# A change to a kernel

A Trainium2 kernel in Tile. Each change is traced through the code before it is run; then its result is given, and at the end why.

## The inputs

From the reference program:

~~~python
D_MODEL = 1024
BATCH = 1
SEQ = 512
DEPTH = 1
CTX_LEN = 256
GRID_W = 64
HY_WIDTH = 512
HY_BANDS = 16
HY_EMB = 2 * HY_BANDS + 1
HY_FILTER_ORDER = 64
HY_DECAY_TARGET = 1e-2
HY_DECAY_SHORT = 0.3
HY_DECAY_LONG = 1.5
RW_HEADS = 8
RW_HEAD = 64
RW_WIDTH = RW_HEADS * RW_HEAD
LORA_W = 64
LORA_A = 64
LORA_G = 128
RW_LN_EPS = 64e-5
SCAN_DIRECTIONS = (False, True)
HY_COLS = 3 * HY_WIDTH
RW_COLS = 3 * RW_WIDTH + LORA_W + LORA_A + LORA_G
GATE_COLS = 2 * D_MODEL
IN_COLS = HY_COLS + RW_COLS + GATE_COLS
RW_SPLITS = (RW_WIDTH, 2 * RW_WIDTH, 3 * RW_WIDTH, 3 * RW_WIDTH + LORA_W, 3 * RW_WIDTH + LORA_W + LORA_A)
STATE_LO = RW_WIDTH
STATE_HI = 3 * RW_WIDTH + LORA_W + LORA_A
N_EXPERTS = 16
D_EXPERT = 2048
EC_CAPACITY = 2
NORM_EPS = 1e-6
kernel_name = 'hyena_rwkv7_ec_moe_diffusion_block'
~~~

The reference program's inputs, by name, type and shape:

~~~text
x: float32 [1, 512, 1024]
c: float32 [1, 1024]
ctx: float32 [1, 256, 1024]
c_ctx: float32 [1024]
mod_w: float32 [1, 1024, 6144]
mod_b: float32 [1, 6144]
norm1_pre: float32 [1, 1024]
norm1_post: float32 [1, 1024]
norm2_pre: float32 [1, 1024]
norm2_post: float32 [1, 1024]
w_in: float32 [1, 1024, 5376]
hy_conv_w: float32 [1, 3, 1536]
hy_conv_b: float32 [1, 1536]
hy_ffn_w1: float32 [1, 33, 64]
hy_ffn_b1: float32 [1, 64]
hy_ffn_w2: float32 [1, 64, 64]
hy_ffn_b2: float32 [1, 64]
hy_ffn_w3: float32 [1, 64, 1024]
hy_freq: float32 [1, 64]
hy_bias: float32 [1, 512]
hy_proj: float32 [1, 512, 1024]
rw_mu: float32 [1, 2, 1792]
rw_w0: float32 [1, 2, 512]
rw_w_up: float32 [1, 2, 64, 512]
rw_a0: float32 [1, 2, 512]
rw_a_up: float32 [1, 2, 64, 512]
rw_g_up: float32 [1, 128, 512]
rw_k_k: float32 [1, 512]
rw_k_a: float32 [1, 512]
rw_r_k: float32 [1, 8, 64]
rw_ln_g: float32 [1, 512]
rw_ln_b: float32 [1, 512]
rw_proj: float32 [1, 512, 1024]
w_out: float32 [1, 1024, 1024]
router_w: float32 [1, 1024, 16]
exp_w1: float32 [1, 16, 1024, 2048]
exp_w3: float32 [1, 16, 1024, 2048]
exp_w2: float32 [1, 16, 2048, 1024]
~~~

## The kernel

This version passes the check below. Parts that the changes do not touch are left out, as marked.

~~~python
import math
from contextlib import ExitStack
import numpy as np
import concourse.bass as bass
import concourse.tile as tile
from concourse import mybir
F32 = mybir.dt.float32
F32R = mybir.dt.float32r
BF16 = mybir.dt.bfloat16
AF = mybir.ActivationFunctionType
ALU = mybir.AluOpType
AX = mybir.AxisListType
PSUM = bass.MemoryType.PSUM
P = 128
D = 1024
T = 512
CT = 256
S = T + CT
HYW = 512
HY = 1536
RW = 1792
NE = 16
CAP = 64
DF = 2048
KD = D // P
C = 64
NCH = S // C
NCC = CT // C
BASE = 16
NM0 = 4
NST = 1
# ... lines 32 to 35 left out
PJO = ((1, 0), (0, 1))
HPB = 300
NPW = 256
NRAW = 2
NW3 = 2
NGT = 3
EWS = ((0,), (0,), (0,))
NMW, NW2, NWH = 2, 5, 3
FW = 72 + 64 + 2 * HYW
# ... lines 45 to 52 stand in the diff
ROWSPLIT = 12
def row_places():
    at, place, t = 0, {}, 0
    for n, (name, k) in enumerate(ROWS):
        if n == ROWSPLIT:
            t, at = 1, 0
        place[name] = (t, at, k)
        at += k
    return place
PLACE = row_places()
def tables():
# ... lines 64 to 71 left out
    gt, ge = s[:, None] > t[None, :], s[:, None] >= t[None, :]
# ... lines 73 to 89 left out
    at, where, parts = 0, {}, []
# ... lines 91 to 95 left out
    tt = np.concatenate([np.arange(0, T, 2), np.arange(1, T, 2)])
# ... lines 97 to 115 left out
def laid_out(inputs):
    a = {n: np.asarray(v) for n, v in inputs.items()}
    out = {n: np.ascontiguousarray(a[n]) for n in _PLAIN}
    cols = np.zeros((2, P, P), np.float32)
    for name, (t, at, k) in PLACE.items():
        cols[t, at:at + k] = a[name].reshape(k, P)
    out["cols"] = np.ascontiguousarray(cols.transpose(2, 0, 1))
    fw = np.zeros((64, FW), np.float32)
    fw[:33, 0:64] = a["hy_ffn_w1"][0]
    for q, name in enumerate(("hy_freq", "hy_ffn_b1", "hy_ffn_b2")):
# ... lines 126 to 131 left out
    lay = lambda v, shape, order: np.ascontiguousarray(v.reshape(shape).transpose(order))
    out["w_in"] = lay(a["w_in"], (KD, P, -1, P), (2, 1, 0, 3))
    out["mod_w"] = lay(a["mod_w"], (2, 4, P, 24, 256), (3, 0, 2, 1, 4))
    for n in ("exp_w1", "exp_w3"):
# ... lines 136 to 148 stand in the diff
            return A.activation(out, in_, func, scale=scale, **kw)
        return A.activation(out, in_, func, bias=bias, scale=scale, **kw)
    def tt(e, out, a, b, op):
        e.tensor_tensor(out, a, b, op=op)
    def stt(out, a, s, b, op0, op1):
        V.scalar_tensor_tensor(out, a, s, b, op0=op0, op1=op1)
    def ts(e, out, a, s1, s2=None, op0=ALU.mult, op1=None):
        kw = {} if op1 is None else {"op1": op1}
        e.tensor_scalar(out, a, s1, s2, op0=op0, **kw)
    def parts(hi, lo, raw, e=V):
        act(hi, raw, AF.Copy)
        tt(e, lo, raw, hi, ALU.subtract)
    cp = ctx.enter_context(tc.tile_pool(name="const", bufs=1))
    raws = ctx.enter_context(tc.tile_pool(name="raw", bufs=NRAW))
    zl = cp.tile([P, P], BF16, name="zl")
    V.memset(zl, 0.0)
    def raw_tile(name):
        return raws.tile([P, 1024], F32, tag="raw", name=name)
# ... lines 167 to 173 left out
    cols = cp.tile([P, 2, P], F32, name="cols")
# ... lines 175 to 182 left out
    g_d = tc.dram_tile([16, P, T], F32, name="g_d")
    h_d = tc.dram_tile([4, P, KD, T // 4], F32, name="h_d")
# ... lines 185 to 189 left out
    w_in = I["w_in"]
    with ExitStack() as t1:
        ps = t1.enter_context(tc.tile_pool(name="ps", bufs=1, space=PSUM))
        def bank(tag, bufs, name):
            return ps.tile([P, 512], F32, tag=tag, bufs=bufs, name=name)
        def pmm(name):
            return bank("mm", 1, name)
        def pfl(name):
            return bank("fl", 1, name)
# ... lines 199 to 209 left out
        tp = tw.enter_context(tc.tile_pool(name="t1", bufs=1))
# ... lines 211 to 228 left out
        def taps(dst, pt, n, before, centre, after, bias=0.0):
# ... lines 230 to 237 left out
        sc = tp.tile([P, KD, 32], F32, name="sc")
        sg = tp.tile([P, T], F32, name="sg")
# ... lines 240 to 297 left out
        p1 = t1.enter_context(ExitStack())
# ... lines 299 to 423 left out
        with ExitStack() as e3:
            hp = e3.enter_context(tc.tile_pool(name="hy", bufs=1))
# ... lines 426 to 445 left out
                    kh = hp.tile([P, 4, P], F32, tag="t_", bufs=1, name=f"kh{i}{q}")
# ... lines 447 to 551 left out
            for f in range(4):
# ... lines 553 to 558 left out
                t_ = hp.tile([P, 2, HYW], F32, tag="t_", name=f"t_{f}")
# ... lines 560 to 565 left out
            for g in range(4):
# ... lines 567 to 573 left out
                act(yo, po[:, 0:256], AF.Copy)
# ... lines 575 to 578 left out
                act(z, z, AF.Copy, scale=col("hy_bias", g))
                stt(yy, yy, hinv[:, g:g + 1], z, ALU.mult, ALU.add)
                tt(V, yy, yy, u[:, g, :], ALU.mult)
                SY.dma_start(out=u_d[g], in_=yy)
# ... lines 583 to 614 stand in the diff
                SY.dma_start(out=x_d.rearrange("m a s t -> (m a s t)").rearrange("(p f) -> p f", p=P), in_=zx[:, 0:f])
            xfs = [rp.tile([P, 2, 2, 4, C], F32, name=f"xf{i}") for i in range(2)]
            for xf in xfs:
                G.memset(xf, 0.0)
            def blocks(dram, first, n, width=C):
                return bass.AP(dram.tensor, dram.offset + first * (width + 1) * width,
# ... lines 621 to 655 stand in the diff
                ap = ap.rearrange("p (a c t) -> p a c t", a=2, t=C)
# ... lines 657 to 692 stand in the diff
                    tt(G, flat(w1), flat(gs), flat(w1), ALU.subtract)
                    tt(G, F[:, 0:3, gi, 0], g3[:, 0:3, C - 1], gm[:, 1:4], ALU.add)
                    tt(G, F[:, 0:3, gi, 1], g3[:, 6:3:-1, C - 1], gm[:, 7:4:-1], ALU.add)
                    act(F[:, 0:3, gi, :], F[:, 0:3, gi, :], AF.Exp, scale=DECAY)
                    act(F[:, 3, gi, 0:1], g3[:, 3, C - 1:C], AF.Exp, scale=DECAY)
                    act(F[:, 3, gi, 1:2], gm[:, 4:5], AF.Exp, scale=DECAY)
                    if bt:
                        act(FE[:, gi, 0:1], gm[:, 0:1], AF.Exp, scale=DECAY)
                        act(FE[:, gi, 1:2], g3[:, 7, C - 1:C], AF.Exp, scale=DECAY)
                    b_ = bs[g].rearrange("p (a t) -> p a t", a=2)
                    if bt == 1:
# ... lines 704 to 723 stand in the diff
                        act(flat(ax), flat(ta), AF.Identity, bias=al, scale=be)
# ... lines 725 to 755 stand in the diff
                            tt(V, M[h][:, gi, d], pss[h][:, 4 * C * d:4 * C * d + 4 * C].rearrange("p (j t) -> p j t", t=C),
                               mask.rearrange("p (j t) -> p j t", j=1).to_broadcast([P, 4, C]), ALU.mult)
# ... lines 758 to 772 stand in the diff
                V.tensor_copy(rt_[F_], nb[F_])
                at = lambda t, o, *dims: bass.AP(t.tensor, t.offset + o, [[t.ap[0][0], 2 * n], *map(list, dims)])
                G.memset(rb, 0.0)
                G.memset(at(rb, 0, [BASE + 1, BASE]), 1.0)
                def contract(out_, sizes, x, y):
# ... lines 778 to 801 stand in the diff
                jx = lambda a, j: 3 - j if a else j
                for gi in range(2):
                    for a in range(2):
                        for h in range(2):
                            m0 = 2 * gi + h
                            src = bass.AP(x_d.tensor, x_d.offset + (2 * (m0 + a * 15 * 4) + a) * 33 * 32,
                                          [[32, 32], [(1 - 2 * a) * 8 * 33 * 32, 16], [1, 32]])
                            SY.dma_start(out=XX[R[h][a], gi].rearrange("p q j t -> p (q j) t"), in_=src)
                def each(fn):
                    for gi in range(2):
                        for j in range(4):
                            for h in range(2):
                                for a in range(2):
# ... lines 815 to 843 stand in the diff
                            r = R[h][a]
                            src = XX[r, gi, 1:3, ::-1] if a else XX[r, gi, 2:0:-1]
                            if h:
                                G.tensor_copy(XF[r, gi, :, :, FC[a]], src)
                            else:
                                act(XF[r, gi, :, :, FC[a]], src, AF.Copy)
# ... lines 850 to 856 stand in the diff
                        if h:
                            V.tensor_copy(XF[r, :, a, :, FC[1 - a]], p3(pz)[r])
                        else:
# ... lines 860 to 923 stand in the diff
                            tt(V, flat4(st), flat4(four(p3)), by4(F[:, j]), ALU.mult)
# ... lines 925 to 940 stand in the diff
                        y_ = bass.AP(y_.tensor, y_.offset + c0 * C, [[y_.ap[0][0], P], [T, 2], [(c1 - c0) * C, 2], [1, C]])
                        if bt == 1:
# ... lines 943 to 1020 stand in the diff
        tw.close()
    w2p = ctx.enter_context(tc.tile_pool(name="w2p", bufs=NW2, side="right"))
    slots, chunks = [w2p], [0]
    def wchunk(name):
# ... lines 1025 to 1027 left out
    t2 = ctx.enter_context(ExitStack())
    ps = t2.enter_context(tc.tile_pool(name="ps2", bufs=1, space=PSUM))
    def bank(tag, bufs, name):
        return ps.tile([P, 512], F32, tag=tag, bufs=bufs, name=name)
# ... lines 1032 to 1037 left out
    mp = t2.enter_context(tc.tile_pool(name="moe", bufs=1))
    xn = mp.tile([P, 4, D], F32, name="xn")
    sm = mp.tile([P, 4, 8], F32, name="sm")
    rt = mp.tile([P, KD, NE], F32, name="rt")
    x1_d = tc.dram_tile([4, P, D], F32, name="x1_d")
    EW = [[(V, G)[i] for i in x] for x in EWS]
    def halves(w, k, name, es):
        src = w.rearrange("(k p) f -> p k f", p=P)
# ... lines 1046 to 1048 left out
        for i in range(0, k, n):
            raw = raw_tile(f"w_{name}{i}").rearrange("p (k f) -> p k f", k=n)
# ... lines 1051 to 1059 left out
    with ExitStack() as e4:
# ... lines 1061 to 1064 left out
        with ExitStack() as e3:
            pj = e3.enter_context(tc.tile_pool(name="pj", bufs=1))
# ... lines 1067 to 1087 left out
                    gt = pj.tile([P, T], F32, tag="gt", bufs=NGT, name=f"gg{i}{q}")
# ... lines 1089 to 1101 left out
        V.tensor_reduce(out=rts, in_=rtm[:, 1].rearrange("p k e -> p e k"), axis=AX.X, op=ALU.add)
        all1 = op.tile([P, P], F32, name="all1")
        G.memset(all1, 1.0)
        pt = bank("tr", 2, "prt")
# ... lines 1106 to 1142 left out
    mp = t2.enter_context(tc.tile_pool(name="moe2", bufs=1))
# ... lines 1144 to 1151 left out
    V.tensor_reduce(out=sx[:, :, 0], in_=lg, axis=AX.X, op=ALU.max)
    tt(V, lg, lg, bc(sx[:, :, 0:1]), ALU.subtract)
    act(lg, lg, AF.Exp)
    V.tensor_reduce(out=sx[:, :, 1], in_=lg, axis=AX.X, op=ALU.add)
    V.reciprocal(sx[:, :, 2], sx[:, :, 1])
    tt(V, lg, lg, bc(sx[:, :, 2:3]), ALU.mult)
    pt = bank("tr", 2, "pta")
# ... lines 1159 to 1163 left out
    src = affT
    for r in range(CAP // 8):
        V.max(out=m8, in_=src)
        V.match_replace(out=work[r % 2], in_to_replace=m8, in_values=src, imm_value=-1.0)
        src = work[r % 2]
# ... lines 1169 to 1172 left out
    V.tensor_tensor_scan(posm, one, sel, 0.0, op0=ALU.mult, op1=ALU.add)
# ... lines 1174 to 1176 left out
    pt = bank("tr", 2, "ptp")
# ... lines 1178 to 1200 left out
        pb = bank("tr", 2, f"pbp{q}")
        mm(pb, sel, affT, start=True, stop=True)
        gb = mp.tile([P, T], F32, tag="gb", name=f"gb{q}")
        act(gb, pb, AF.Copy)
        pb = bank("tr", 2, f"pbq{q}")
        mm(pb, sel, posm, start=True, stop=True)
# ... lines 1207 to 1266 left out
        s_ = sm[:, n, :]
# ... lines 1268 to 1272 left out
        SY.dma_start(out=out[0, n * P:(n + 1) * P, :], in_=fo[n])
# ... lines 1274 to 1279 left out
    arrays, I = {}, {}
# ... lines 1281 to 1289 left out
~~~

## The check

Each version is built for the chip and then run in the instruction-level simulator with its race detector on. The run must end, and the outputs must be finite and agree with the reference within bounds. A version can fail by a data race, a semaphore race, a deadlock, NaN or inf, wrong values, a read of memory that it has not written, or a refusal by the build. The simulator fills memory that was never written with NaN and refuses most reads of bytes that still belong to an earlier tile. Tile gives a tile its slot at its first write; tiles of one tag take their slots in the order in which the code first writes them, while other ready work may be reordered; a deadlock over slots is found when the kernel is built.

## Change 1, to the kernel above

~~~diff
--- before.py
+++ after.py
@@ -45,8 +45,9 @@
 DECAY = -math.exp(-0.5) / 2.0
 EPS = 1e-6
 EPS_LN = 64e-5
-GRP, HOP = 0.65, 1.45
 NMS, NAR, NBK, NUV, NBT = (3, 2), 3, 1, 2, 2
+WORDS = {"k3": 3 * T}
+TWO = {}
 ROWS = [("c", 8), ("c_ctx", 8), ("norm1_pre", 8), ("rw_mu", 28), ("rw_w0", 8), ("rw_a0", 8), ("rw_k_k", 4),
         ("rw_k_a", 4), ("rw_r_k", 4), ("rw_ln_g", 4), ("rw_ln_b", 4), ("hy_bias", 4), ("norm2_pre", 8),
         ("hy_conv_w", 36), ("hy_conv_b", 12), ("mod_b", 48)]
@@ -136,13 +137,155 @@
         out[n] = lay(a[n], (NE, KD, P, 4, 512), (0, 3, 2, 1, 4))
     out["exp_w2"] = lay(a["exp_w2"], (NE, 4, 4, P, D), (0, 1, 3, 2, 4))
     return out
+class Plan:
+    def __init__(self, nc):
+        self.on, self.ops, self.open, self.nc = False, [], None, nc
+        self.last = {}
+    def engine(self, name):
+        real, plan = getattr(self.nc, name), self
+        class Proxy:
+            def __getattr__(self, what):
+                f = getattr(real, what)
+                if not plan.on:
+                    return f
+                return lambda *a, **k: plan.add(name, what, f, a, k)
+        return Proxy()
+    def cut(self):
+        self.open = None
+    @staticmethod
+    def region(ap):
+        lo, hi = 0, 0
+        for s, n in list(ap.ap)[1:]:
+            lo, hi = lo + min(0, s * (n - 1)), hi + max(0, s * (n - 1))
+        if str(ap.space).endswith(bass.MemoryType.DRAM):
+            return ap.tensor.name, 0, 1, 0, 1 << 40, True
+        w, n = ap.ap[0]
+        p, f = ap.offset // w, ap.offset % w
+        return ap.tensor.name, p, p + n, f + lo, f + hi + 1, False
+    def add(self, engine, what, f, a, k):
+        aps = [x for x in list(a) + list(k.values()) if isinstance(x, bass.AP) and hasattr(x.tensor, "name")]
+        out = k.get("out", a[0] if a else None)
+        outs = [out] + ([k["accum_out"]] if "accum_out" in k else [])
+        reads = [self.region(x) for x in aps if not any(x is o for o in outs)]
+        writes = [self.region(x) for x in outs]
+        if engine == "tensor":
+            writes = [(w[0], w[1], w[2], 0, 1 << 30, False) for w in writes]
+        n = lambda x: math.prod(m for _, m in list(x.ap)[1:])
+        size = n(k["in_"]) if what == "tensor_reduce" else n(out)
+        call = (f, a, k)
+        if engine == "tensor":
+            lhs = a[1]
+            rows, cols = lhs.ap[0][1], n(lhs)
+            single = lhs.dtype == F32R or what == "transpose"
+            if what == "transpose" or min(rows, cols) > 64 or single:
+                place, t = None, 0.2 if what == "transpose" else size * (0.00055 if single else 0.00175) + 0.02
+            else:
+                place, t = (lhs.offset // lhs.ap[0][0], out.offset // out.ap[0][0]), 0.116 * size / 64
+            if self.open is None:
+                self.open = dict(e=engine, calls=[], cost=0.15, small=[], lat=0.35, reads=[], writes=[])
+                self.ops.append(self.open)
+            o = self.open
+            o["calls"].append(call)
+            o["reads"] += reads
+            o["writes"] += writes
+            if place:
+                o["small"].append((place, max(t, 0.116)))
+            else:
+                o["cost"] += t
+            return None
+        self.open = None
+        if what == "dma_start":
+            src = k["in_"]
+            run = list(src.ap)[-1][1] * 4 if list(src.ap)[-1][0] == 1 else 4
+            size = math.prod(m for _, m in src.ap) * 4
+            cost, lat = 0.07, 2.2 + size / (180e3 if run >= 512 else 60e3)
+        elif engine == "gpsimd":
+            cost, lat = 0.1 + 0.0023 * size, 0.1
+        elif engine == "scalar":
+            cost, lat = 0.15 + 0.0009 * size, 0.15
+        else:
+            cost, lat = 0.07 + (0.0021 if what == "tensor_tensor_scan" else 0.00103) * size, 0.13
+        self.ops.append(dict(e=engine, calls=[call], cost=cost, lat=lat, reads=reads, writes=writes))
+        return None
+    def run(self, tc):
+        self.on, self.open = False, None
+        for o in self.ops:
+            if o.get("small"):
+                o["cost"] += sum(t for _, t in o["small"]) / min(4, len(set(p for p, _ in o["small"])))
+        ops, seen = self.ops, {}
+        hit = lambda x, y: x[1] < y[2] and y[1] < x[2] and x[3] < y[4] and y[3] < x[4]
+        for i, o in enumerate(ops):
+            o["i"], o["pred"], o["succ"] = i, {}, []
+            def after(j, full):
+                if j != i:
+                    o["pred"][j] = o["pred"].get(j, False) or full
+            for r in o["reads"]:
+                for j, w in seen.setdefault(r[0], ([], []))[0]:
+                    if hit(r, w):
+                        after(j, True)
+            for w in o["writes"]:
+                ws, rs = seen.setdefault(w[0], ([], []))
+                for j, x in rs:
+                    if hit(w, x):
+                        after(j, True)
+                if not w[5]:
+                    for j, x in ws:
+                        if hit(w, x):
+                            after(j, True)
+                inside = lambda x: w[1] <= x[1] and x[2] <= w[2] and w[3] <= x[3] and x[4] <= w[4] and not w[5]
+                ws[:] = [x for x in ws if not inside(x[1])]
+                rs[:] = [x for x in rs if not inside(x[1])]
+            for w in o["writes"]:
+                seen[w[0]][0].append((i, w))
+            for r in o["reads"]:
+                seen[r[0]][1].append((i, r))
+            for j in o["pred"]:
+                ops[j]["succ"].append(i)
+        for o in reversed(ops):
+            o["rank"] = o["cost"] + max((o["lat"] + ops[j]["rank"] for j in o["succ"]), default=0.0)
+        left = [len(o["pred"]) for o in ops]
+        ready = {}
+        for o in ops:
+            o["from"] = 0.0
+            if not o["pred"]:
+                ready.setdefault(o["e"], []).append(o)
+        free, order = {}, []
+        while any(ready.values()):
+            best = None
+            for e, rs in ready.items():
+                if rs:
+                    t = free.get(e, 0.0)
+                    o = min(rs, key=lambda o: (max(t, o["from"]), -o["rank"]))
+                    s = max(t, o["from"])
+                    if best is None or s < best[0]:
+                        best = (s, o)
+            s, o = best
+            ready[o["e"]].remove(o)
+            free[o["e"]] = s + o["cost"]
+            o["at"] = s
+            order.append(o)
+            for j in o["succ"]:
+                p = ops[j]
+                p["from"] = max(p["from"], s + o["cost"] + o["lat"])
+                left[j] -= 1
+                if not left[j]:
+                    ready.setdefault(p["e"], []).append(p)
+        self.span = max(free.values())
+        with tc.manual_schedule():
+            for o in order:
+                for f, a, k in o["calls"]:
+                    f(*a, **k)
+        self.ops = []
 def program(nc, tc, I, out, dbg=None):
     ctx = ExitStack()
-    V, G, A, TE, SY = nc.vector, nc.gpsimd, nc.scalar, nc.tensor, nc.sync
+    plan = Plan(nc)
+    V, G, A, TE, SY = (plan.engine(e) for e in ("vector", "gpsimd", "scalar", "tensor", "sync"))
+    cut = plan.cut
     def dump(name, ap):
         if dbg and name in dbg:
             SY.dma_start(out=dbg[name], in_=ap)
-    mm = TE.matmul
+    def mm(*a, **k):
+        return TE.matmul(*a, **k)
     def act(out, in_, func, bias=0.0, scale=1.0, accum=None):
         kw = {} if accum is None else {"accum_out": accum}
         if func == AF.Copy:
@@ -583,32 +726,33 @@
                 if dbg and "yhy" in dbg:
                     SY.dma_start(out=dbg["yhy"][:, g, :], in_=yy)
         p1.close()
-        def gates(i, q, h):
-            pt = pfl(f"pgate{q}{i}")
-            for n in range(4):
-                o = HY + RW + ((i + n) % 2) * D + ((i + n) // 2) * P
-                w = raw_tile(f"w_gate{q}{i + n}").rearrange("p (k f) -> p k f", k=KD)
-                SY.dma_start(out=w, in_=w_in[o // P])
-                for k in range(KD):
-                    mm(pt[:, P * n:P * n + P], w[:, k, :], h[:, k, :], start=k == 0, stop=k == KD - 1)
-                    if k % 4 == 3:
-                        yield 0.9, 0.0
-            t_ = fp.tile([P, T], F32, tag="stg", bufs=NST, name=f"gt{q}{i}")
-            act(t_, pt, AF.Tanh, scale=0.5)
-            SY.dma_start(out=g_d[i:i + 4, :, q * P:q * P + P].rearrange("n p t -> p n t"),
-                         in_=t_.rearrange("p (n t) -> p n t", n=4))
         we.close()
         with ExitStack() as e2:
-            fp = e2.enter_context(tc.tile_pool(name="fp", bufs=1, side="right"))
-            rq = e2.enter_context(tc.tile_pool(name="rq", bufs=1))
             rp = e2.enter_context(tc.tile_pool(name="rw", bufs=1))
             fwd_seq = list(range(NCH))
             bwd_seq = list(range(NCC - 1, -1, -1)) + list(range(NCH - 1, NCC - 1, -1))
             seqs = (fwd_seq, bwd_seq)
             HR = (slice(0, 64), slice(64, 128))
+            rings = {}
+            def turns(key, make, n):
+                r = rings.setdefault(key, [[], 0])
+                if len(r[0]) < n:
+                    r[0].append(make(f"{key}_{len(r[0])}"))
+                r[1] += 1
+                return r[0][(r[1] - 1) % n]
+            def buf(key, shape, n=1):
+                size = math.prod(shape[1:])
+                t = turns(key, lambda name: rp.tile([P, WORDS.get(key, size)], F32, name=name), TWO.get(key, n))[:, 0:size]
+                if len(shape) == 2:
+                    return t
+                d = "abcdef"[:len(shape) - 1]
+                return t.rearrange(f"p ({' '.join(d)}) -> p {' '.join(d)}", **dict(zip(d[1:], shape[2:])))
+            sbank = lambda key, n, name: turns("ps" + key, lambda name: bank(key, n, name), n)
+            smm = lambda name: sbank("mm", 1, name)
+            sfl = lambda name: sbank("fl", 1, name)
             N_d = [tc.dram_tile([32, C + 1, C], F32, name=f"N_d{n}") for n in range(2)]
             X_d = [tc.dram_tile([64, 2, 33, 32], F32, name=f"X_d{n}") for n in range(2)]
-            zx = rq.tile([P, 3 * T], F32, tag="k3", name="zx")
+            zx = buf("k3", [P, 3 * T])
             G.memset(zx, 0.0)
             for x_d in X_d:
                 f = x_d.shape[0] * 2 * 33 * 32 // P
@@ -621,35 +765,31 @@
                                [[BASE * (width + 1), n * width // BASE], [width, BASE], [1, BASE]])
             us = []
             for g in range(4):
-                ur = rq.tile([P, 2, 2, P], F32, tag="gs", name=f"ur{g}")
+                ur = buf("gs", [P, 2, 2, P])
                 A.dma_start(out=ur, in_=I["ups"][g])
                 u_ = rp.tile([P, 2, 2, P], F32R, name=f"us{g}")
                 act(u_, ur, AF.Copy)
                 for i in range(2):
                     tt(G, u_[HR[1 - i], i], ur[HR[1 - i], i], u_[HR[1 - i], i], ALU.subtract)
                 us.append(u_)
+            def gates(i, q, h):
+                pt = sfl(f"pgate{q}{i}")
+                for n in range(4):
+                    o = HY + RW + ((i + n) % 2) * D + ((i + n) // 2) * P
+                    w = turns("raw", raw_tile, NRAW).rearrange("p (k f) -> p k f", k=KD)
+                    SY.dma_start(out=w, in_=w_in[o // P])
+                    for k in range(KD):
+                        mm(pt[:, P * n:P * n + P], w[:, k, :], h[:, k, :], start=k == 0, stop=k == KD - 1)
+                        if k % 4 == 3:
+                            cut()
+                t_ = buf("stg", [P, T], NST)
+                act(t_, pt, AF.Tanh, scale=0.5)
+                SY.dma_start(out=g_d[i:i + 4, :, q * P:q * P + P].rearrange("n p t -> p n t"),
+                             in_=t_.rearrange("p (n t) -> p n t", n=4))
             bs = [rp.tile([P, T], F32, name=f"bs{g}") for g in range(4)]
             Y = [rp.tile([P, 2, T], F32, name=f"Y{i}") for i in range(2)]
             state = [None, None]
-            done, filled, levelled = set(), set(), set()
-            clock = [0.0]
-            def weave(streams):
-                at, wait, todo = [0.0] * len(streams), [None] * len(streams), list(range(len(streams)))
-                while todo:
-                    free = [i for i in todo if wait[i] is None or wait[i]()]
-                    i = next((i for i in free if at[i] <= clock[0]), None)
-                    if i is None:
-                        clock[0] = min(at[i] for i in free)
-                        continue
-                    wait[i] = None
-                    r = next(streams[i], False)
-                    if r is False:
-                        todo.remove(i)
-                    elif callable(r):
-                        wait[i] = r
-                    else:
-                        clock[0] += r[0]
-                        at[i] = clock[0] + r[1]
+            plan.on = True
             def both(ap, bt):
                 if bt == 0:
                     return ap.rearrange("p (a c t) -> p a c t", a=1, t=C).to_broadcast([P, 2, 4, C])
@@ -657,36 +797,36 @@
                 return ap if bt == 1 else ap[:, ::-1]
             def pieces(u):
                 sg, bt, nm = u["sg"], u["bt"], u["nm"]
-                W = 2 * C if bt else C
-                AR = u["AR"] = rp.tile([P, 2, 2, 4, W], F32, tag="AR", bufs=NAR, name=f"AR{nm}")
-                BK = u["BK"] = rp.tile([P, 2, 2, 4, 2, C], F32, tag="BK", bufs=NBK, name=f"BK{nm}")
-                F = u["F"] = rp.tile([P, 4, 2, 2], F32, tag="F", bufs=3, name=f"F{nm}")
-                FE = u["FE"] = rp.tile([P, 2, 2], F32, tag="FE", bufs=3, name=f"FE{nm}")
+                AA = u["AA"] = buf("AA", [P, 2, 2, 4, C], NAR)
+                AR = u["AR"] = buf("AR", [P, 2, 2, 4, C], NAR) if bt else None
+                BK = u["BK"] = buf("BK", [P, 2, 2, 4, 2, C], NBK)
+                F = u["F"] = buf("F", [P, 4, 2, 2], 3)
+                FE = u["FE"] = buf("FE", [P, 2, 2], 3)
                 n = T if bt else CT
                 b4 = lambda t: t.rearrange("p a (c t) -> p a c t", t=C)
                 for gi in range(2):
                     g = 2 * sg + gi
                     e = f"{nm}{gi}"
-                    k3 = rq.tile([P, 3, n], F32, tag="k3", name=f"k3{e}")
+                    k3 = buf("k3", [P, 3, n])
                     SY.dma_start(out=k3, in_=k3_d[g][:, :, CT:] if bt else k3_d[g][:, :, 0:CT])
-                    w1 = rq.tile([P, 2, CT], F32, tag="w1", name=f"w1{e}")
-                    ta = rq.tile([P, 2, CT], F32, tag="ta", name=f"ta{e}")
+                    w1 = buf("w1", [P, 2, CT])
+                    ta = buf("ta", [P, 2, CT])
                     for d in range(2):
                         part = 0 if bt == 0 else 1 + ((bt == 2) != (d == 1))
                         sl = slice(CT * part, CT * (part + 1))
-                        pus = pmm(f"pus{e}{d}")
+                        pus = smm(f"pus{e}{d}")
                         for i, dst in enumerate((w1, ta)):
                             pu = pus[:, CT * i:CT * (i + 1)]
                             mm(pu, us[g][:, i, d, :], lh[:, i, sl], start=True, stop=False)
                             mm(pu, us[g][HR[i], i, d, :], ll[HR[i], sl], start=False, stop=True)
                             b0 = 14 + 8 * i + 4 * d + g
                             act(dst[:, d], pu, AF.Tanh, bias=par[:, b0:b0 + 1], scale=0.5)
-                        yield 0.7, 2.0
+                        cut()
                     flat = lambda t: t.rearrange("p a t -> p (a t)")
                     ts(V, flat(w1), flat(w1), 1.0, None, ALU.add)
-                    gs = rq.tile([P, 2, CT], F32, tag="gs", name=f"gs{e}")
+                    gs = buf("gs", [P, 2, CT])
                     V.tensor_tensor_scan(flat(gs), K("cmask"), flat(w1), 0.0, op0=ALU.mult, op1=ALU.add)
-                    gm = rq.tile([P, 8], F32, tag="gm", bufs=2, name=f"gm{e}")
+                    gm = buf("gm", [P, 8], 2)
                     g3 = flat(gs).rearrange("p (c t) -> p c t", t=C)
                     V.tensor_copy(gm, g3[:, :, 31])
                     tt(V, g3, g3, gm.rearrange("p (c a) -> p c a", a=1).to_broadcast([P, 8, C]), ALU.subtract)
@@ -704,20 +844,20 @@
                         ts(V, b_, ta, par[:, 46 + g:47 + g], par[:, 50 + g:51 + g], ALU.mult, ALU.add)
                     elif bt == 2:
                         stt(b_[:, ::-1], ta, par[:, 46 + g:47 + g], b_[:, ::-1], ALU.mult, ALU.add)
-                    E1 = rq.tile([P, 2, CT], F32, tag="E1", name=f"E1{e}")
-                    E3 = rq.tile([P, 2, CT], F32, tag="E3", name=f"E3{e}")
+                    E1 = buf("E1", [P, 2, CT])
+                    E3 = buf("E3", [P, 2, CT])
                     xs_ = ((w1, gs, DECAY), (gs, w1, -DECAY))
                     for d, (x1, x2, sgn) in enumerate(xs_):
                         act(E1[:, d], x1[:, d], AF.Exp, scale=sgn)
                         act(E3[:, d], x2[:, d], AF.Exp, scale=-sgn)
-                    tt(V, AR[:, gi, :, :, 0:C], both(k3[:, 0], bt), b4(E1), ALU.mult)
+                    tt(V, AA[:, gi], both(k3[:, 0], bt), b4(E1), ALU.mult)
                     if bt:
-                        rz = rq.tile([P, T], F32, tag="rz", name=f"rz{e}")
+                        rz = buf("rz", [P, T])
                         SY.dma_start(out=rz, in_=cz_d[g][:, CT:])
-                        E2 = rq.tile([P, 2, CT], F32, tag="E1", name=f"E2{e}")
+                        E2 = buf("E1", [P, 2, CT])
                         for d, (x1, x2, sgn) in enumerate(xs_):
                             act(E2[:, d], x2[:, d], AF.Exp, scale=sgn)
-                        tt(G, AR[:, gi, :, :, C:], both(rz, bt), b4(E2), ALU.mult)
+                        tt(G, AR[:, gi], both(rz, bt), b4(E2), ALU.mult)
                     for s_ in range(2):
                         ax = gs if s_ == 0 else ta
                         be, al = par[:, 30 + 8 * s_ + g:31 + 8 * s_ + g], par[:, 34 + 8 * s_ + g:35 + 8 * s_ + g]
@@ -725,31 +865,31 @@
                         tt(V, flat(ax), flat(ax), flat(E3), ALU.mult)
                         tt(G if s_ else V, BK[:, gi, :, :, s_, :], b4(ax), both(k3[:, 1 + s_], bt), ALU.mult)
                     if bt == 2:
-                        kr = rq.tile([P, T], F32, tag="E3", name=f"kr{g}")
-                        vz = rq.tile([P, T], F32, tag="w1", name=f"vz{g}")
+                        kr = buf("E3", [P, T])
+                        vz = buf("w1", [P, T])
                         SY.dma_start(out=vz, in_=cz_d[8 + g][:, CT:])
                         for r, n3 in ((HR[0], 2), (HR[1], 1)):
                             tt(G, kr[r], k3[r, n3], rz[r], ALU.mult)
                         tt(V, bs[g], bs[g], kr, ALU.mult)
-                        pb = pmm(f"pbs{g}")
+                        pb = smm(f"pbs{g}")
                         mm(pb, K("bones"), bs[g], start=True, stop=True)
                         tt(V, bs[g], pb, vz, ALU.mult)
-                        yield 0.9, 0.0
+                        cut()
             at = lambda d, j: 3 - j if d else j
             def scores(u, part):
-                nm, AR, BK = u["nm"], u["AR"], u["BK"]
-                M = [rp.tile([P, 2, 2, 4, C], F32, tag=f"M{h}{part}", bufs=NMS[part], name=f"M{nm}{h}{part}") for h in range(2)]
+                nm, AR, BK = u["nm"], u["AR" if part else "AA"], u["BK"]
+                M = [buf(f"M{h}{part}", [P, 2, 2, 4, C], NMS[part]) for h in range(2)]
                 u["MA" if part == 0 else "MR"] = M
                 cols_ = slice(C * part, C * part + C)
                 for gi in range(2):
-                    pss = [bank("sc", 2, f"ps{nm}{gi}{part}{h}") for h in range(2)]
+                    pss = [sbank("sc", 2, f"ps{nm}{gi}{part}{h}") for h in range(2)]
                     for d in range(2):
                         for j in range(4):
                             o = C * (4 * d + j)
                             for r in HR:
                                 for h in range(2):
                                     bk = BK[HR[h], gi, d, at(d, j)].rearrange("p a t -> p (a t)")
-                                    mm(pss[h][r, o:o + C], bk[:, r], AR[HR[h], gi, d, at(d, j), cols_], start=True, stop=True)
+                                    mm(pss[h][r, o:o + C], bk[:, r], AR[HR[h], gi, d, at(d, j)], start=True, stop=True)
                     for h in range(2):
                         for d in range(2):
                             mask = K("maskb" if d else "maskf")[:, cols_]
@@ -758,15 +898,15 @@
                         if part == 0:
                             SY.dma_start(out=u["N_d"][2 * gi + h::4, 0:C].rearrange("m s t -> s m t"),
                                          in_=M[h][HR[h], gi].rearrange("p d j t -> p (d j) t"))
-                    yield 1.2, 1.0
+                    cut()
             def inverses(u):
                 n = 64
                 nm = u["nm"]
-                nb = rp.tile([P, BASE, BASE], F32, tag="nb", name=f"nb{nm}")
-                rb = rp.tile([P, BASE, BASE], F32, tag="rb", name=f"rb{nm}")
-                rt_ = rp.tile([P, BASE, BASE], F32, tag="rt", name=f"rt{nm}")
-                pr = rp.tile([P, 512], F32, tag="pr", name=f"pr{nm}")
-                pa = rp.tile([P, 64], F32, tag="pa", name=f"pa{nm}")
+                nb = buf("nb", [P, BASE, BASE])
+                rb = buf("rb", [P, BASE, BASE])
+                rt_ = buf("rt", [P, BASE, BASE])
+                pr = buf("pr", [P, 512])
+                pa = buf("pa", [P, 64])
                 SY.dma_start(out=nb, in_=blocks(u["N_d"], 0, 32))
                 F_, B_ = slice(0, n), slice(n, 2 * n)
                 V.tensor_copy(rt_[B_], nb[B_].rearrange("p a b -> p b a"))
@@ -778,24 +918,23 @@
                     p_ = pr[0:2 * n, 0:math.prod(sizes)].rearrange("p (a b c) -> p a b c", b=sizes[1], c=sizes[2])
                     tt(V, p_, x, y, ALU.mult)
                     V.tensor_reduce(out=out_, in_=p_, axis=AX.X, op=ALU.add)
-                with tc.high_priority(offset=HPB):
-                    for i in range(1, 4):
-                        contract(at(rb, 16 * i, [68, 4], [1, i]), (4, i, i),
-                                 at(rb, 0, [68, 4], [1, i], [16, i]), at(rt_, i, [68, 4], [0, i], [16, i]))
-                    for m, o in ((4, 0), (4, 136), (8, 0)):
-                        a_ = 8 * m if o else 0
-                        contract(at(pa, a_, [m, m], [1, m]), (m, m, m),
-                                 at(rt_, o + m, [1, m], [0, m], [16, m]), at(rb, o, [0, m], [1, m], [16, m]))
-                        contract(at(rb, o + 16 * m, [16, m], [1, m]), (m, m, m),
-                                 at(rb, o + 17 * m, [16, m], [0, m], [1, m]), at(pa, a_, [0, m], [1, m], [m, m]))
+                for i in range(1, 4):
+                    contract(at(rb, 16 * i, [68, 4], [1, i]), (4, i, i),
+                             at(rb, 0, [68, 4], [1, i], [16, i]), at(rt_, i, [68, 4], [0, i], [16, i]))
+                for m, o in ((4, 0), (4, 136), (8, 0)):
+                    a_ = 8 * m if o else 0
+                    contract(at(pa, a_, [m, m], [1, m]), (m, m, m),
+                             at(rt_, o + m, [1, m], [0, m], [16, m]), at(rb, o, [0, m], [1, m], [16, m]))
+                    contract(at(rb, o + 16 * m, [16, m], [1, m]), (m, m, m),
+                             at(rb, o + 17 * m, [16, m], [0, m], [1, m]), at(pa, a_, [0, m], [1, m], [m, m]))
                 V.tensor_copy(rt_, rb.rearrange("p a b -> p b a"))
                 SY.dma_start(out=blocks(u["X_d"], 0, 64, 32), in_=rb)
                 SY.dma_start(out=blocks(u["X_d"], 64, 64, 32), in_=rt_)
             def levels(u):
                 nm, M, x_d = u["nm"], u["MA"], u["X_d"]
-                XX = rp.tile([P, 2, 4, 4, 32], F32, tag="XX", name=f"X{nm}")
-                PP = rp.tile([P, 2, 2, 4, 32], F32, tag="PP", name=f"PP{nm}")
-                P2 = rp.tile([P, 2, 4, 32], F32, tag="P2", name=f"P2{nm}")
+                XX = buf("XX", [P, 2, 4, 4, 32])
+                PP = buf("PP", [P, 2, 2, 4, 32])
+                P2 = buf("P2", [P, 2, 4, 32])
                 XF = u["X"] = u["xf"]
                 R = [[slice(64 * h + 32 * a, 64 * h + 32 * a + 32) for a in range(2)] for h in range(2)]
                 FC = (slice(0, 32), slice(32, 64))
@@ -815,29 +954,29 @@
                                     fn(R[h][a], h, a, gi, j)
                 def m32(out_, lhs, rhs, r, c):
                     mm(out_, lhs, rhs, start=True, stop=True, tile_position=(r.start, c.start))
-                plv = lambda n: bank("lv", 1, f"lv{nm}{n}")
+                plv = lambda n: sbank("lv", 1, f"lv{nm}{n}")
                 p3 = lambda pt: pt[:, 0:CT].rearrange("p (g j t) -> p g j t", g=2, t=32)
                 p4 = lambda pt: pt.rearrange("p (i g j t) -> p i g j t", i=2, g=2, t=32)
                 pp = plv(0)
                 for i in range(2):
                     each(lambda r, h, a, g, j: m32(p4(pp)[r, i, g, jx(a, j)], M[h][r, g, a ^ i, j, FC[a]], XX[r, g, 3 * i, jx(a, j)], r, r))
-                yield 1.6, HOP
+                cut()
                 mk = K("p16").rearrange("p (i a t) -> p i a t", i=2, a=1).to_broadcast([P, 2, 8, 32])
                 tt(V, PP.rearrange("p i g j t -> p i (g j) t"), pp.rearrange("p (i c t) -> p i c t", i=2, t=32), mk, ALU.mult)
                 py = plv(1)
                 each(lambda r, h, a, g, j: m32(p3(py)[r, g, j], XX[r, g, 2, j], PP[r, 0, g, j], r, r))
-                yield 0.8, 0.0
+                cut()
                 x0 = XX[:, :, 0].rearrange("p g j t -> p g (j t)")
                 tt(V, x0, py[:, 0:CT].rearrange("p (g c) -> p g c", g=2), x0, ALU.add)
                 px = plv(2)
                 for i in range(2):
                     each(lambda r, h, a, g, j: m32(p4(px)[r, i, g, j], PP[r, i, g, j], XX[r, g, 2 - i, j], r, r))
-                yield 1.6, HOP
+                cut()
                 x12 = XX[:, :, 2:0:-1].rearrange("p g i j t -> p i g (j t)")
                 tt(V, x12, px.rearrange("p (i g c) -> p i g c", i=2, g=2), x12, ALU.add)
                 pq = plv(3)
                 each(lambda r, h, a, g, j: m32(p3(pq)[R[h][1 - a], g, j], M[h][r, g, a, j, FC[1 - a]], XX[r, g, 0, jx(a, j)], r, R[h][1 - a]))
-                yield 0.8, HOP
+                cut()
                 for gi in range(2):
                     for h in range(2):
                         for a in range(2):
@@ -850,7 +989,7 @@
                 V.tensor_copy(P2, p3(pq))
                 pz = plv(4)
                 each(lambda r, h, a, g, j: m32(p3(pz)[r, g, j], P2[R[h][1 - a], g, j], XX[R[h][1 - a], g, 1, jx(1 - a, j)], R[h][1 - a], r))
-                yield 0.8, HOP
+                cut()
                 for a in range(2):
                     for h in range(2):
                         r = R[h][a]
@@ -860,64 +999,60 @@
                             act(XF[r, :, a, :, FC[1 - a]], p3(pz)[r], AF.Copy)
             def values(u):
                 nm, sg, bt, BK = u["nm"], u["sg"], u["bt"], u["BK"]
-                UV = u["UV"] = rp.tile([P, 2, 2, 4, P], F32, tag="UV", bufs=NUV, name=f"UV{nm}")
-                BT = u["BT"] = rp.tile([P, 2, 2, 4, P], F32, tag="BT", bufs=NBT, name=f"BT{nm}")
-                u4 = UV.rearrange("p g d j (h i) -> p (g d j) h i", h=2)
-                G.memset(u4[0:64, :, 0], 0.0)
-                G.memset(u4[64:128, :, 1], 0.0)
+                UV = u["UV"] = [buf(f"UV{h}", [P, 2, 2, 4, C], NUV) for h in range(2)]
+                BT = u["BT"] = buf("BT", [P, 2, 2, 4, P], NBT)
                 for gi in range(2):
                     src = vt_d[2 * sg + gi].rearrange("(c t) p -> t c p", t=C)
                     for d in range(2):
                         cs = seqs[d][4 * bt:4 * bt + 4]
                         for h in range(2):
                             s_ = src[:, min(cs):min(cs) + 4, 64 * h:64 * h + 64]
-                            SY.dma_start(out=UV[HR[1 - h], gi, d, :, 64 * h:64 * h + 64], in_=s_[:, ::-1] if d else s_)
+                            SY.dma_start(out=UV[h][HR[1 - h], gi, d], in_=s_[:, ::-1] if d else s_)
                 for gi in range(2):
                     for d in range(2):
-                        pt = bank("sc", 2, f"pb{nm}{gi}{d}")
+                        pt = sbank("sc", 2, f"pb{nm}{gi}{d}")
                         for j in range(4):
                             transpose(pt[:, j * P:(j + 1) * P], BK[:, gi, d, 3 - j if d else j].rearrange("p a t -> p (a t)"))
                         act(BT[:, gi, d].rearrange("p j t -> p (j t)"), pt, AF.Copy)
-                        yield 1.0, 1.0
+                        cut()
             def steps(u):
                 nm, sg, bt = u["nm"], u["sg"], u["bt"]
-                M, X, UV, BT, AR, F = (u[n] for n in ("MA", "X", "UV", "BT", "AR", "F"))
+                M, X, UV, BT, AA, AR, F = (u[n] for n in ("MA", "X", "UV", "BT", "AA", "AR", "F"))
                 quad = [(gi, d, h) for gi in range(2) for d in range(2) for h in range(2)]
                 four = lambda pt: pt[:, 0:4 * C].rearrange("p (g d i) -> p g d i", g=2, d=2)
                 flat4 = lambda t: t.rearrange("p g d i -> p (g d) i")
                 by4 = lambda f: f.rearrange("p g d -> p (g d)").rearrange("p (a o) -> p a o", o=1).to_broadcast([P, 4, C])
-                new_state = lambda n: rp.tile([P, 2, 2, C], F32, tag=f"st{sg}", bufs=2, name=f"st{nm}{n}")
-                st, t_st = state[sg], 0.0
+                new_state = lambda n: buf(f"st{sg}", [P, 2, 2, C], 2)
+                st = state[sg]
                 if bt:
                     old, st = st, new_state("e")
                     tt(V, flat4(st), flat4(old), by4(u["FE"]), ALU.mult)
-                    t_st = clock[0] + 0.9
                 for j in range(4):
                     lc = (j, 3 - j)
                     first = bt == 0 and j == 0
-                    X1 = rp.tile([P, 2, 2, C], F32, tag="X1", bufs=2, name=f"X1{nm}{j}")
-                    p1 = bank("st", 2, f"p1{nm}{j}")
+                    X1 = buf("X1", [P, 2, 2, C], 2)
+                    p1 = sbank("st", 2, f"p1{nm}{j}")
                     for gi, d, h in quad:
-                        mm(four(p1)[HR[h], gi, d], M[h][:, gi, d, j], UV[:, gi, d, j, 64 * h:64 * h + 64],
+                        mm(four(p1)[HR[h], gi, d], M[h][:, gi, d, j], UV[h][:, gi, d, j],
                            start=gi == 0 and d == 0, stop=first and gi == 1 and d == 1)
-                    yield GRP, max(0.0, t_st - clock[0] - GRP)
+                    cut()
                     if not first:
                         for gi, d, h in quad:
-                            mm(four(p1)[HR[h], gi, d], AR[HR[h], gi, d, lc[d], 0:C], st[HR[h], gi, d], start=False,
+                            mm(four(p1)[HR[h], gi, d], AA[HR[h], gi, d, lc[d]], st[HR[h], gi, d], start=False,
                                stop=gi == 1 and d == 1)
                     V.tensor_copy(X1, four(p1))
-                    yield GRP, HOP
-                    p2 = bank("st", 2, f"p2{nm}{j}")
+                    cut()
+                    p2 = sbank("st", 2, f"p2{nm}{j}")
                     for gi, d, h in quad:
                         mm(four(p2)[HR[h], gi, d], X[HR[h], gi, d, j], X1[HR[h], gi, d], start=True, stop=True)
-                    V.tensor_copy(UV[0:64, :, :, j, 0:64], four(p2)[0:64])
-                    act(UV[64:128, :, :, j, 64:128], four(p2)[64:128], AF.Copy)
-                    yield GRP, HOP
+                    V.tensor_copy(UV[0][0:64, :, :, j], four(p2)[0:64])
+                    act(UV[1][64:128, :, :, j], four(p2)[64:128], AF.Copy)
+                    cut()
                     old = st
                     if bt < 2 or j < 3:
-                        p3 = bank("st", 2, f"p3{nm}{j}")
+                        p3 = sbank("st", 2, f"p3{nm}{j}")
                         for gi, d, h in quad:
-                            mm(four(p3)[HR[h], gi, d], BT[:, gi, d, j, 64 * h:64 * h + 64], UV[:, gi, d, j, 64 * h:64 * h + 64],
+                            mm(four(p3)[HR[h], gi, d], BT[:, gi, d, j, 64 * h:64 * h + 64], UV[h][:, gi, d, j],
                                start=True, stop=True)
                         st = new_state(j)
                         if first:
@@ -925,16 +1060,15 @@
                         else:
                             tt(V, st, four(p3), old, ALU.add)
                             tt(V, flat4(st), flat4(st), by4(F[:, j]), ALU.mult)
-                        t_st = clock[0] + GRP + HOP + 0.4
-                        yield GRP, 0.0
+                        cut()
                     if bt:
-                        yb = bank("ya", 1, f"yb{nm}{j}")
+                        yb = sbank("ya", 1, f"yb{nm}{j}")
                         for gi, d, h in quad:
-                            mm(four(yb)[HR[h], gi, d], UV[:, gi, d, j, 64 * h:64 * h + 64], u["MR"][h][:, gi, d, j],
+                            mm(four(yb)[HR[h], gi, d], UV[h][:, gi, d, j], u["MR"][h][:, gi, d, j],
                                start=gi == 0 and d == 0, stop=False)
-                        yield GRP, 0.0
+                        cut()
                         for gi, d, h in quad:
-                            mm(four(yb)[HR[h], gi, d], old[HR[h], gi, d], AR[HR[h], gi, d, lc[d], C:2 * C], start=False,
+                            mm(four(yb)[HR[h], gi, d], old[HR[h], gi, d], AR[HR[h], gi, d, lc[d]], start=False,
                                stop=gi == 1 and d == 1)
                         c0, c1 = (seqs[d][4 * bt + j] - NCC for d in range(2))
                         y_ = Y[sg]
@@ -943,78 +1077,64 @@
                             act(y_, four(yb), AF.Copy)
                         else:
                             tt(V, y_, four(yb), y_, ALU.add)
-                        yield GRP, 0.0
+                        cut()
                 state[sg] = st
             def epilogue(g):
                 y = Y[g // 2][:, g % 2]
                 if dbg and "ysum" in dbg:
                     SY.dma_start(out=dbg["ysum"][:, g, :], in_=y)
-                pep = lambda n: bank("sc", 2, f"{n}{g}")
-                gup = rq.tile([P, P], F32, tag="gm2", name=f"gup{g}")
-                A.dma_start(out=gup, in_=I["rw_g_up"][0][:, g * P:(g + 1) * P])
+                pep = lambda n: sbank("sc", 2, f"{n}{g}")
+                gup = buf("gm2", [P, P])
+                SY.dma_start(out=gup, in_=I["rw_g_up"][0][:, g * P:(g + 1) * P])
                 pm_ = pep("pmu")
                 mm(pm_, K("bones"), y, start=True, stop=True)
                 stt(y, pm_, -1.0 / C, y, ALU.mult, ALU.add)
-                yield 0.9, 2.5
-                sq = rq.tile([P, T], F32, tag="rz", name=f"sq{g}")
+                cut()
+                sq = buf("rz", [P, T])
                 act(sq, y, AF.Square)
                 pm_ = pep("pva")
                 for i in range(4):
                     mm(pm_[:, 2 * i:2 * i + 2], sq[:, i * P:(i + 1) * P], K("bones")[:, 0:65:64], start=True, stop=True)
-                yield 0.9, 3.5
-                v8 = rq.tile([P, 8], F32, tag="v8", name=f"v8{g}")
+                cut()
+                v8 = buf("v8", [P, 8])
                 act(v8, pm_[:, 0:8], AF.Sqrt, bias=par[:, 55:56], scale=1.0 / C)
                 V.reciprocal(v8, v8)
-                vw = rq.tile([P, 8, C], F32, tag="E3", name=f"vw{g}")
+                vw = buf("E3", [P, 8, C])
                 A.copy(out=vw, in_=v8.rearrange("p (h a) -> p h a", a=1).to_broadcast([P, 8, C]))
                 vw = vw.rearrange("p h c -> p (h c)")
                 pm_ = pep("pvb")
                 for i in range(4):
                     mm(pm_[:, i * P:(i + 1) * P], vw[:, i * P:(i + 1) * P], ident, start=True, stop=True)
-                yield 1.0, 0.0
+                cut()
                 tt(V, y, pm_, y, ALU.mult)
                 ts(V, y, y, col("rw_ln_g", g), col("rw_ln_b", g), ALU.mult, ALU.add)
                 tt(G, y, y, bs[g], ALU.add)
                 pg = pep("pg")
                 mm(pg, gup, sg, start=True, stop=True)
-                yield 0.9, 0.0
+                cut()
                 stt(y, pg, 0.5, y, ALU.mult, ALU.mult)
                 SY.dma_start(out=y_d[g], in_=y)
                 if dbg and "yrw" in dbg:
                     SY.dma_start(out=dbg["yrw"][:, g, :], in_=y)
             units = [dict(sg=n % 2, bt=n // 2, nm=f"{n % 2}{n // 2}", N_d=N_d[n % 2], X_d=X_d[n % 2], xf=xfs[n % 2]) for n in range(6)]
-            def unit(n):
-                u = units[n]
-                yield lambda: n < 3 or n - 3 in done
-                yield lambda: n < 1 or n - 1 in filled
-                yield from pieces(u)
-                yield 0.0, 10.0
-                yield from scores(u, 0)
+            for u in units:
+                pieces(u)
+                scores(u, 0)
                 inverses(u)
-                t_inv = clock[0] + 22.0
-                yield lambda: n < 2 or n - 2 in done
                 if u["bt"]:
-                    yield from scores(u, 1)
-                yield from values(u)
-                filled.add(n)
-                yield lambda: n < 1 or n - 1 in levelled
-                yield 0.0, max(0.0, t_inv - clock[0])
-                yield from levels(u)
-                levelled.add(n)
-                yield from steps(u)
-                done.add(n)
-            def endings(sg):
-                yield lambda: 4 + sg in done
-                for g in (2 * sg, 2 * sg + 1):
-                    yield from epilogue(g)
-            def all_gates():
-                for q in range(4):
-                    hh = fp.tile([P, KD, T // 4], F32, tag="hh", name=f"hh{q}")
-                    SY.dma_start(out=hh, in_=h_d[q])
-                    for i in range(0, 16, 4):
-                        yield from gates(i, q, hh)
-            with tc.manual_schedule(engines={mybir.EngineType.PE}):
-                weave([unit(n) for n in range(6)] + [endings(0), endings(1), all_gates()])
+                    scores(u, 1)
+                values(u)
+                levels(u)
+                steps(u)
+                if u["bt"] == 2:
+                    for g in (2 * u["sg"], 2 * u["sg"] + 1):
+                        epilogue(g)
+            for q in range(4):
+                hh = buf("hh", [P, KD, T // 4])
+                SY.dma_start(out=hh, in_=h_d[q])
+                for i in range(0, 16, 4):
+                    gates(i, q, hh)
+            plan.run(tc)
             ts(V, modA[:, 1, :, 0], mcol[:, 3, :, 0], 1.0, None, ALU.add)
             tt(V, modA[:, 1, :, 0], modA[:, 1, :, 0], col("norm2_pre", 0, 8), ALU.mult)
             dump("mcol", mcol)
~~~

### Trace

1. The hunks in order.
   - Constants: `GRP, HOP` go; `WORDS` and an empty `TWO` arrive.
   - `Plan`: a proxy per engine records calls, builds region dependencies, list-schedules, and emits under `tc.manual_schedule()`.
   - `program`: engines become proxies, and `mm` becomes a function.
   - Pools: `fp` and `rq` are gone. `turns`/`buf`/`sbank` hand out persistent tiles in rings from `rp`, `ps` and `raws`.
   - `gates` moves below; `weave` goes; `plan.on = True` is set after `Y`.
   - `pieces`: the double-width `AR` is split into `AA` and `AR`.
   - `scores`, `inverses`, `levels`: `buf`/`sbank`, with `cut()` in place of yields; the high-priority block goes.
   - `values`: `UV` becomes two tiles of width C, and the `u4` lines and their two memsets go.
   - `steps`: reads `UV[h]`, `AA`, `AR`.
   - `epilogue`: rings, and the `gup` load moves to SY.
   - Driver: a sequential loop over units, then gates, then `plan.run(tc)`.

2. Does `Plan` lose an order? Reads are pushed for every AP among the arguments except objects identical to an output. `V.reciprocal(v8, v8)` thus records no read. Its write region still meets the earlier `act(v8, ...)` write through `for j, x in ws`, with `w[5]` False, so that order holds. DRAM skips write-after-write only; `N_d` is written by `scores`, read by `inverses`, and rewritten two units later after that read, through `rs`. Consecutive matmuls are merged only while `self.open` is set, and any other engine's call clears it, so a merged op is contiguous in program order and no cycle among ops can form. The emitted order is topological, and Tile still adds the semaphores.

3. Do the rings preserve lifetimes? Units are recorded one after another. With `n=2`, `st0` gives tile 0, 1, 0, ...; at step j, `old` is read by `yb` before step j+1's `new_state` writes the same tile, in recorded order, and the write-after-read edge keeps it. `E1` with one buffer serves E1 then E2: `tt(V, AA[:, gi], ..., b4(E1), ...)` is recorded before E2's exponentials. `w1` is reused as `vz` after the last exponential of `w1`, 512 words in both. `k3` starts as `zx` with 1536 words, and later slices are 3·256 or 3·512 words. These close.

4. Space. Old `AR` was at most 2·2·4·128 = 2048 words times 3; now `AA` and `AR` are 1024 words times 3 each. Old `UV` was 2048 words times 2; now there are two keys of 1024 words times 2. The other shapes are carried over, so growth is about nil. PSUM: mm 1, fl 1, sc 2, st 2, lv 1, ya 1 make 8 banks, the eight that the Trainium skill's PSUM page gives per partition.

5. `AA`/`AR` writers and readers. `AA[:, gi]` is written whole for gi 0 and 1, [P,2,4,64]. `AR` exists only if `bt`; `scores(u, 1)` and the `yb` matmuls run only if `bt`. Index `[HR[h], gi, d, lc[d]]` is 64 columns, which matches the old slices `0:C` and `C:2*C`. This closes.

6. `UV`, the remaining altered buffer: who writes each half? The removed lines were `G.memset(u4[0:64, :, 0], 0.0)` and `G.memset(u4[64:128, :, 1], 0.0)`. They filled rows 0–63 of the h=0 columns and rows 64–127 of the h=1 columns. The load kept in `values` is `SY.dma_start(out=UV[h][HR[1 - h], gi, d], ...)`. For h=0 it covers `HR[1]`, rows 64–127; for h=1 it covers `HR[0]`, rows 0–63. Over gi 0,1 and d 0,1 it fills all four j blocks of those halves only.

7. Is the other half read before a write? Unit 0, bt=0, j=0: `mm(four(p1)[HR[h], gi, d], M[h][:, gi, d, j], UV[h][:, gi, d, j], ...)`. Both operands span all 128 partitions, so for h=0 the contraction includes rows 0–63 of `UV0_0`, and for h=1 rows 64–127 of `UV1_0`. Their first writers are `V.tensor_copy(UV[0][0:64, :, :, j], four(p2)[0:64])` and `act(UV[1][64:128, :, :, j], ...)`. These come after p2, whose input `X1` is copied from p1. The write therefore depends on the very matmul that reads those bytes; no reordering can put it first.

8. Could another line have filled them? `buf("UV0", ...)` calls `rp.tile` on first use and writes nothing. The remaining memsets in this region act on `zx`, `xf`, `rb`. `TWO` and `WORDS` do not touch UV. The names `UV0`, `UV1` occur in `values` alone, and the `rw` pool is opened inside this block, so the left-out lines cannot have written these tiles.

9. Might the matching rows of `M[h]` be zero and make the read harmless? `M[h][HR[h]]` is written by the masked score product, the same rows stored to `N_d`; and the bytes are fetched either way, with 0 times NaN still NaN. So the read is of bytes with no writer under this tile. The `rw` pool opens after `p1.close()` and `we.close()`, so the space may hold bytes of earlier tiles, which the simulator refuses, or never-written bytes, which hold NaN.

10. Later trips. Units 2 and on reuse the ring of 2: `UV0_0` then carries unit 0's p2 results in rows 0–63 where zero was needed, which would give wrong sums in p1. This is secondary, since unit 0 comes first.

11. Remaining places. The raw ring makes two tiles of tag `raw` with `NRAW` 2. `gup` on SY is a plain load, and the skill's DMA page runs SP loads on the same engines. `levels` keeps its operands, and `xf` is still zeroed before recording.

12. Weighing. The scheduler and the rings hold on the printed lines. The certain fault, on every schedule, is unit 0's first p1 matmul reading the half of `UV[h]` that lost its memset. The forecast is a stop on memory that no write of this tile reached; NaN reaching an output is the less likely label for the same fault.

Verdict before the run: it reads memory that it has not written, or goes out of bounds (chance of passing: 3 in 100).

### Result

The version read memory that it had not written, or went out of bounds.

~~~text
RuntimeError: Attempt to read data for sbuf tensor UV0_0_2486 (id: 302) accessed memory that's potentially conflicting with
  - II_2184 (line 694, 
~~~

## Trying a fix

Steps 6 to 9 found it: `UV0_0_2486` is the first `UV[0]`, whose rows 0–63 p1 reads unwritten. The cut message's `II_2184` and 694 belong to the conflicting access. `values` must again zero rows `HR[h]` of each `UV[h]` per unit, curing step 10 too.

~~~diff
--- before.py
+++ after.py
@@ -1002,4 +1002,6 @@
                 UV = u["UV"] = [buf(f"UV{h}", [P, 2, 2, 4, C], NUV) for h in range(2)]
                 BT = u["BT"] = buf("BT", [P, 2, 2, 4, P], NBT)
+                for h in range(2):
+                    G.memset(UV[h][HR[h]].rearrange("p g d j i -> p (g d j i)"), 0.0)
                 for gi in range(2):
                     src = vt_d[2 * sg + gi].rearrange("(c t) p -> t c p", t=C)
~~~

Each memset is recorded before the unit's p1, so the region edges put it after the last reads of the ring slot and before the new ones. It and the loads cover disjoint rows that together fill the tile. No space is added. The risk left is a second fault in the recorded schedule, hidden because the first run stopped early; the printed lines show none. Chance of passing: 72 in 100.

The patched version passed the check.

The run confirms that two memsets per unit supply the missing rows, and that nothing hidden behind the first stop fails this check; the patched version was not run on a chip. The patch cures the fault. It adds no more order than the zeros need, and gives up only the removal of the memsets; the split stays. `Plan`, the rings and the load of `gup` passed together and were not tested alone. One sentence of the try needs mending: `II_2184` has the form of a tile's name, as `UV0_0_2486` has, so it is read here as the earlier tile that held the bytes and not as an access; its lines are not printed.

## Why change 1 failed

Two rules meet: the simulator refuses most reads of bytes that still belong to an earlier tile, and a full-height product reads both halves of its operand whoever filled them. Before the change the two memsets over `u4` protected these lines in each unit.

A chip would be harmed, as the code shows: stale bytes enter the sum through the `HR[h]` rows of `M[h]`, which hold the scores also sent to `N_d`.

The trace in hindsight. The forecast was right, and by the right cause. Step 6 decided it by setting the removed memsets beside the rows that the load still covers, and step 7 showed that the only other writer depends on the reading matmul. The message settles the choice left open in step 9: the simulator refused bytes that may still belong to an earlier tile, and did not report NaN. Step 10's stale rows from unit 2 on are absent from the patched version, because its memsets run for each unit.

To carry over. When a tile is split in a rewrite and memsets disappear with the old view, list by partition range what each remaining write covers, and compare it, for every use of the tile, with the partitions that each matmul contracts over before a later write reaches them.
